# A change to a kernel

A Trainium2 kernel in Tile for eight cores. Each change is traced through the code before it is run; then its result is given, and at the end why.

## The inputs

From the reference program:

~~~python
D_MODEL = 1024
BATCH = 1
SEQ = 256
DEPTH = 2
CTX_LEN = 256
GRID_W = 64
ROPE_BASE = 10000.0
EPS = 1e-6
DA_HEADS = 4
DA_DIM = 64
DA_VDIM = 2 * DA_DIM
Q_BLOCK = 128
SW_HEADS = 8
SW_KV_HEADS = 2
SW_GROUP = SW_HEADS // SW_KV_HEADS
SW_DIM = 64
WINDOW = 128
RT_HEADS = 4
RT_KDIM = 64
RT_VDIM = 128
RT_CHUNK = 128
BRANCH_W = 512
N_BRANCH = 3
SPLIT_SIZES = (
    DA_HEADS * 2 * DA_DIM, DA_HEADS * 2 * DA_DIM, DA_HEADS * DA_VDIM,
    SW_HEADS * SW_DIM, SW_KV_HEADS * SW_DIM, SW_KV_HEADS * SW_DIM,
    RT_HEADS * RT_KDIM, RT_HEADS * RT_KDIM, RT_HEADS * RT_VDIM,
    RT_HEADS * RT_VDIM,
    N_BRANCH * D_MODEL,
)
D_IN = sum(SPLIT_SIZES)
N_EXPERTS = 16
N_GROUPS = 4
EXPERTS_PER_GROUP = N_EXPERTS // N_GROUPS
TOP_K = 2
D_EXPERT = 512
kernel_name = "hybrid_diffusion_trunk_diffattn_swa_retnet_groupmoe"
_drawn_inputs = setup_float32
def setup_float32(seed: int = 0) -> dict:
    key = jax.random.key(0)
    ks = jax.random.split(key, 24)
    nrm = lambda k, shape, s: jax.random.normal(k, shape, jnp.float32) * s
    L, D, E, F = DEPTH, D_MODEL, N_EXPERTS, D_EXPERT
    gamma_logit = jnp.log(2.0 ** (5.0 + jnp.arange(RT_HEADS, dtype=jnp.float32)) - 1.0)
    return {
        "x": nrm(ks[0], (BATCH, SEQ, D), 1.0),
        "c": nrm(ks[1], (BATCH, D), 1.0),
        "ctx": nrm(ks[2], (BATCH, CTX_LEN, D), 1.0),
        "c_ctx": nrm(ks[3], (D,), 1.0),
        "w_ada": nrm(ks[4], (L, D, 6 * D), 0.5 * D ** -0.5),
        "b_ada": nrm(ks[5], (L, 6 * D), 0.01),
        "norm_mix_g": 1.0 + nrm(ks[6], (L, D), 0.05),
        "norm_ffn_g": 1.0 + nrm(ks[7], (L, D), 0.05),
        "w_in": nrm(ks[8], (L, D, D_IN), D ** -0.5),
        "diff_lambda": nrm(ks[9], (L, 4, DA_DIM), 0.1),
        "diff_subln_g": 1.0 + nrm(ks[10], (L, DA_VDIM), 0.05),
        "swa_sink": nrm(ks[11], (L, SW_HEADS), 0.5),
        "ret_decay": gamma_logit + nrm(ks[12], (L, 2, RT_HEADS), 0.1),
        "ret_gn_g": 1.0 + nrm(ks[13], (L, RT_HEADS * RT_VDIM), 0.05),
        "w_branch": nrm(ks[14], (L, N_BRANCH, BRANCH_W, D), BRANCH_W ** -0.5),
        "w_out": nrm(ks[15], (L, D, D), D ** -0.5),
        "router_w": nrm(ks[16], (D, E), D ** -0.5),
        "router_b": nrm(ks[17], (E,), 0.01),
        "w_exp_gate": nrm(ks[18], (L, E, D, F), D ** -0.5),
        "w_exp_up": nrm(ks[19], (L, E, D, F), D ** -0.5),
        "w_exp_down": nrm(ks[20], (L, E, F, D), F ** -0.5),
        "final_g": 1.0 + nrm(ks[21], (D,), 0.05),
    }
def setup_float32(seed=0):
    import zlib
    import numpy as np
    out = dict(_drawn_inputs(seed))
    spreads = {}
    factors = {'swa_sink': 8.0}
    for name, (base, spread) in spreads.items():
        noise = np.random.default_rng([zlib.crc32(name.encode()), seed]).standard_normal(out[name].shape)
        drawn = base * np.exp(spread * noise) if base else spread * noise
        out[name] = jnp.asarray(drawn.astype(out[name].dtype))
    for name, factor in factors.items():
        out[name] = (out[name] * factor).astype(out[name].dtype)
    return out
def setup_inputs():
    return {k: jnp.asarray(v).astype(jnp.bfloat16) for k, v in setup_float32(0).items()}
~~~

## The kernel

This version passes the check below. Parts that the changes do not touch are left out, as marked.

~~~python
import math
import numpy as np
import ml_dtypes
from concourse import mybir, bass
BF = mybir.dt.bfloat16
F32 = mybir.dt.float32
ALU = mybir.AluOpType
AF = mybir.ActivationFunctionType
AX = mybir.AxisListType
G8 = [list(range(8))]
ALLC = ("core_a", "core_b", "hbm")
NBF = ml_dtypes.bfloat16
def input_shard_spec():
    return {
        "w_exp_gate": (None, ALLC, None, None),
        "w_exp_up": (None, ALLC, None, None),
        "w_exp_down": (None, ALLC, None, None),
        "w_out": (None, ALLC, None),
    }
def host_tables():
    t = {}
    eye = np.eye(128, dtype=np.float32)
    rot = np.zeros((128, 128), np.float32)
    for m in range(128):
        if m % 64 < 32:
            rot[m + 32, m] = -1.0
# ... lines 27 to 33 stand in the diff
    cols = np.tile(np.arange(64, dtype=np.float32), 4)
    ang = np.concatenate([rows[:, None] * inv, cols[:, None] * inv], axis=-1).astype(np.float32)
    cos = np.tile(np.cos(ang).T, (4, 1)).astype(np.float32)
    sin = np.tile(np.sin(ang).T, (4, 1)).astype(np.float32)
    t["cr"] = np.concatenate([cos, sin], 1).astype(np.float32)
    lt = np.zeros((128, 16, 4), np.float32)
    for a in range(16):
        lt[:, a, :a % 4] = 1.0
    gp = np.tile(np.array([4, 3, 2, 1], np.float32), (128, 1))
    p = np.arange(128)
    pa, pq = p // 64, p % 16
    tok = pa * 16 + pq
    m4 = (tok[:, None] == tok[None, :]).astype(np.float32) / 1024
    ez = []
    for z in range(2):
        m = np.arange(128) % 64
        ez.append(((m // 32 == z)[None, :] & (tok[:, None] == (m % 32)[None, :])).astype(np.float32) / 1024)
    nh = np.full((128, 4), -0.5, np.float32)
    es = np.zeros((64, 2, 4, 128), np.float32)
    for z in range(2):
        for m in range(128):
            es[z * 32 + tok[m], z, (m // 16) % 4, m] = 1.0
    er = np.zeros((64, 128), np.float32)
    for m in range(128):
        er[(m // 16) % 4, m] = 1.0
    t["es"] = np.concatenate([es.reshape(64, 1024), er], 1).astype(NBF)
    t["cf"] = np.concatenate([eye, m4, ez[0], ez[1], lt.reshape(128, 64), gp, nh], 1).astype(np.float32)
    sf, sb = [], []
    for s in range(2):
        sl = slice(s * 128, s * 128 + 128)
        sf.append(np.concatenate([cos[:, sl], sin[:, sl]], 1))
        qp = s * 128 + np.arange(128)[:, None]
        kp = np.arange(256)[None, :]
        sb.append(np.where(np.abs(qp - kp) <= 128, 0.0, -1e30))
    t["sf"] = np.concatenate(sf, 0).astype(np.float32)
    t["sb"] = np.concatenate(sb, 0).astype(NBF)
    pf = np.zeros((8, 128, 8), np.float32)
# ... lines 71 to 78 left out
def kernel(tc, ins, outs):
    nc = tc.nc
    V, S, P, T, D = nc.vector, nc.scalar, nc.gpsimd, nc.tensor, nc.sync
    tabs = {k: nc.inline_tensor(np.ascontiguousarray(v), name="tb_" + k) for k, v in host_tables().items()}
    from contextlib import ExitStack
    with ExitStack() as es:
# ... lines 85 to 89 left out
        dp = es.enter_context(tc.tile_pool(name="dram", bufs=1, space=bass.MemoryType.DRAM))
# ... lines 91 to 94 left out
        def sm(shape):
            return pp.tile(shape, F32, name="sm", tag="sm", bufs=2)
# ... lines 97 to 101 left out
        def evac(out, in_, eng=None):
# ... lines 103 to 105 left out
            else:
                S.activation(out, in_, AF.Copy)
        vsq = V.snap(V.partition_id() % 2)
        vp2 = V.snap(V.partition_id() * 2)
        vh = V.snap(V.partition_id() // 2)
        ph2 = P.snap((P.partition_id() // 2) * 2)
# ... lines 112 to 114 left out
        st8 = {}
# ... lines 116 to 118 left out
        pfd = [6]
        def pf(out, in_):
            i = D.dma_start(out=out, in_=in_)
            if len(chain) >= pfd[0]:
                tc.add_manual_dep(i.ins, chain[-pfd[0]].ins.name, DEP, reason="bounded prefetch depth")
            if gate_[0] is not None:
                tc.add_manual_dep(i.ins, gate_[0].ins.name, DEP, reason="prefetch window")
                gate_[1] -= 1
                if gate_[1] == 0:
                    gate_[0] = None
            chain.append(i)
        def window(inst, depth):
# ... lines 131 to 139 stand in the diff
            V.tensor_scalar_mul(xh, x, -0.5)
            V.tensor_scalar(yi, yi, -1.0, float(0x5F3759DF), ALU.mult, ALU.add)
            for _ in range(2):
                V.tensor_tensor(w, out, out, ALU.mult)
                V.tensor_tensor(w, w, xh, ALU.mult)
                V.scalar_tensor_tensor(out, w, 1.5, out, ALU.add, ALU.mult)
        svA = cp.tile([32, 128], BF, name="svA")
        S.dma_start(out=svA[0:8, :], in_=ins["c"][0].rearrange("(k p) -> k p", p=128))
        S.dma_start(out=svA[8:16, :], in_=ins["c_ctx"][:].rearrange("(k p) -> k p", p=128))
        sp = cp.tile([128, 8], F32, name="sp")
        cb = cp.tile([128, 512], BF, name="cb")
        S.dma_start(out=cb[:], in_=tabs["cb"][:])
        s128 = sp[:, 4:5]
        ident, rot, tri, slot = cb[:, 0:128], cb[:, 128:256], cb[:, 256:384], cb[:, 384:512]
        def load_adaA(l):
            w = wp.tile([128, 8, 256], BF, name="wadaA", tag="wadaA", bufs=1)
            src = ins["w_ada"][l].rearrange("(k p) c -> p k c", p=128)[:, :, bass.ds(pid * 256, 256)]
# ... lines 157 to 159 left out
        def load_adaB(l):
            w = wp.tile([128, 8, 512], BF, name="wadaB", tag="wadaB", bufs=1)
            src = ins["w_ada"][l].rearrange("(k p) c -> p k c", p=128)[:, :, bass.ds(pid * 512 + 2048, 512)]
# ... lines 163 to 166 left out
        D.dma_start(out=svA[16:18, :], in_=ins["b_ada"][0, bass.ds(pid * 256, 256)].rearrange("(i p) -> i p", p=128))
        D.dma_start(out=svA[18:20, :], in_=ins["norm_mix_g"][0, bass.ds((pid % 4) * 256, 256)].rearrange("(i p) -> i p", p=128))
        xr = ap.tile([64, 1024], BF, name="xr", tag="h1")
        for z in range(2):
            D.dma_start(out=xr[32 * z:32 * z + 32, :], in_=ins["x" if z == 0 else "ctx"][0][bass.ds(pid * 32, 32), :])
        rdk = cp.tile([128, 4, 4], BF, name="rdk")
        D.dma_start(out=rdk[:], in_=ins["ret_decay"][:].rearrange("l f h -> (l f h)").unsqueeze(0).broadcast_to([128, 16]).rearrange("p (a h) -> p a h", h=4))
        D.dma_start(out=sp[:], in_=tabs["pf"][bass.ds(pid * 128, 128), :])
# ... lines 175 to 181 left out
        def small_loads():
            D.dma_start(out=es[:], in_=tabs["es"][:])
            D.dma_start(out=fgr[:], in_=ins["final_g"][:].rearrange("(r f) -> r f", r=4))
            D.dma_start(out=dl[:].rearrange("p l a b -> p (l a b)"),
                        in_=ins["diff_lambda"][:].rearrange("l a b -> (l a b)").unsqueeze(0).broadcast_to([128, 512]))
            D.dma_start(out=snk[:].rearrange("p l h -> p (l h)"), in_=ins["swa_sink"][:].rearrange("l h -> (l h)").unsqueeze(0).broadcast_to([128, 16]))
            D.dma_start(out=hgn[:, 0].rearrange("p l f -> p (l f)"), in_=ins["diff_subln_g"][:].rearrange("l f -> (l f)").unsqueeze(0).broadcast_to([128, 256]))
            for l in range(2):
                D.dma_start(out=hgn[:, 1, l, :], in_=ins["ret_gn_g"][l:l + 1, bass.ds(hq * 128, 128)].broadcast_to([128, 128]))
            D.dma_start(out=rwb[:], in_=ins["router_w"][:].rearrange("(k p) e -> p k e", p=128))
            D.dma_start(out=rb[:], in_=ins["router_b"][:].unsqueeze(0).broadcast_to([128, 16]))
        sv = cp.tile([128, 128], BF, name="sv")
        V.memset(sv[:], 0.0)
        def load_win(l):
# ... lines 196 to 201 left out
            def ld(dst, off, n):
                h = 4 if n > 64 else 8
                for k in range(0, 8, h):
                    pf(dst[:, k:k + h], src[:, k:k + h, bass.ds(off, n)])
# ... lines 206 to 223 left out
            if l == 0:
                rope_tabs()
                st8["rest"] = rest
# ... lines 227 to 229 left out
        def load_mid(l):
            wb = wp.tile([128, 3, 4, 128], BF, name="wb", tag="wb", bufs=1)
            wo = wp.tile([128, 1024], BF, name="wo", tag="wo", bufs=1)
            for b in range(3):
                pf(out=wb[:, b], in_=ins["w_branch"][l, b].rearrange("(k p) c -> p k c", p=128)[:, :, bass.ds(pid * 128, 128)])
# ... lines 235 to 242 left out
        def load_gu(l):
            r = []
            for e in range(2):
                a = ld_exp([128, 8, 512], ins["w_exp_gate"][l, e].rearrange("(k p) c -> p k c", p=128))
                b = ld_exp([128, 8, 512], ins["w_exp_up"][l, e].rearrange("(k p) c -> p k c", p=128))
                r.append((a, b))
# ... lines 249 to 252 left out
        def vecs():
            for l in range(2):
                D.dma_start(out=sv[6 * l:6 * l + 2, :], in_=ins["b_ada"][l, bass.ds(pid * 256, 256)].rearrange("(i p) -> i p", p=128))
                D.dma_start(out=sv[6 * l + 2:6 * l + 6, :], in_=ins["b_ada"][l, bass.ds(pid * 512 + 2048, 512)].rearrange("(i p) -> i p", p=128))
                D.dma_start(out=sv[12 + 6 * l:14 + 6 * l, :], in_=ins["norm_mix_g"][l, bass.ds((pid % 4) * 256, 256)].rearrange("(i p) -> i p", p=128))
                D.dma_start(out=sv[14 + 6 * l:18 + 6 * l, :], in_=ins["norm_ffn_g"][l, bass.ds((pid % 2) * 512, 512)].rearrange("(i p) -> i p", p=128))
# ... lines 259 to 263 left out
        def rope_tabs():
            D.dma_start(out=sf[:], in_=tabs["sf"][bass.ds(sq * 128, 128), :])
            D.dma_start(out=wmask[:], in_=tabs["sb"][bass.ds(sq * 128, 128), :])
# ... lines 267 to 269 left out
        def loads2():
            st8["wB0"] = load_adaB(0)
            vecs()
            D.dma_start(out=cf[:], in_=tabs["cf"][:])
            st8["rest"]()
# ... lines 275 to 277 left out
        idf, m4, ez = cf[:, 0:128], cf[:, 128:256], [cf[:, 256:384], cf[:, 384:512]]
        ltm = cf[:, 512:576].rearrange("p (a b) -> p a b", b=4)
        gpri, nhalf = cf[:, 576:580], cf[:, 580:584]
        ones = cp.tile([128, 128], BF, name="ones")
        P.memset(ones[:], 1.0)
# ... lines 283 to 287 left out
        S.activation(tcd[:], svtA[:, 0:16], AF.Tanh, scale=0.5)
        tc2 = cp.tile([128, 16], F32, name="tc2")
        P.tensor_scalar(tc2[:], tcd[:], 1.0, 0.5, ALU.add, ALU.mult)
        cnd = cp.tile([128, 16], F32, name="cnd")
        P.tensor_tensor(cnd[:], tc2[:], svtA[:, 0:16], ALU.mult)
        cond = cp.tile([128, 2, 2, 8], BF, name="cond")
        P.tensor_copy(cond[:, 0].rearrange("p a b -> p (a b)"), cnd[:])
        P.tensor_tensor(cond[:, 1].rearrange("p a b -> p (a b)"), cnd[:], cond[:, 0].rearrange("p a b -> p (a b)"), ALU.subtract)
        wd = [cp.tile([128, 4, 128], F32, name=f"wd{l}") for l in range(2)]
        dt = ap.tile([128, 2, 128], F32, name="dt", tag="snd0")
        P.iota(dt[:], [[-128, 2], [1, 128]], base=0, channel_multiplier=-1, allow_small_or_imprecise_dtypes=True)
        P.tensor_scalar(dt[:], dt[:], s128, None, ALU.add)
        dm = ap.tile([128, 2, 2, 128], BF, name="dm", tag="ho1")
        nd = ap.tile([128, 2, 2, 128], F32, name="nd", tag="snd1")
        for f in range(2):
            S.activation(nd[:, f], dt[:], AF.Relu, scale=1.0 if f == 0 else -1.0)
            V.tensor_scalar(dm[:, f], dt[:], 1.0 if f == 0 else -1.0, 0.0, ALU.mult, ALU.is_ge)
        def decay_logs():
            rz = cp.tile([128, 4], F32, name="rz")
            V.tensor_copy(rz[:], rdk[:, :, bass.ds(vh, 1)].rearrange("p a h -> p (a h)"))
            ra = cp.tile([128, 4], F32, name="ra")
            S.activation(ra[:], rz[:], AF.Abs)
            S.activation(ra[:], ra[:], AF.Exp, scale=-1.0)
# ... lines 311 to 314 left out
            for it in range(2):
                ey = cp.tile([128, 4], F32, name=f"ey{it}")
                S.activation(ey[:], y[:], AF.Exp)
                n_, d_ = cp.tile([128, 4], F32, name=f"hn{it}"), cp.tile([128, 4], F32, name=f"hd{it}")
                V.tensor_tensor(d_[:], u[:], ey[:], ALU.add)
                V.tensor_tensor(n_[:], u[:], ey[:], ALU.subtract)
                V.reciprocal(d_[:], d_[:])
                V.scalar_tensor_tensor(n_[:], n_[:], 2.0, d_[:], ALU.mult, ALU.mult)
                V.tensor_tensor(y[:], y[:], n_[:], ALU.add)
            V.scalar_tensor_tensor(lg[:], rz[:], 0.0, y[:], ALU.min, ALU.subtract)
# ... lines 325 to 330 left out
        def decay_consts():
            for l in range(2):
                t0 = ap.tile([128, 4, 128], F32, name="t0", tag="mt", bufs=2)
                t1 = ap.tile([128, 4, 128], F32, name="t1", tag="mu", bufs=1)
                f0, f1 = slice(2 * l, 2 * l + 1), slice(2 * l + 1, 2 * l + 2)
                S.activation(t0[:, 0:2], nd[:, 0], AF.Exp, scale=lg[:, f0])
                S.activation(t1[:, 0:2], nd[:, 1], AF.Exp, scale=lg[:, f1])
                S.activation(t0[:, 2:4], dt[:], AF.Exp, scale=lg[:, f0], bias=lg256[:, f0])
                S.activation(t1[:, 2:4], dt[:], AF.Exp, scale=nlg[:, f1], bias=lg256[:, f1])
                pool_(t0[:, 0:2], t0[:, 0:2], dm[:, 0], ALU.mult)
                P.tensor_tensor(t1[:, 0:2], t1[:, 0:2], dm[:, 1], ALU.mult)
                P.tensor_tensor(wd[l][:], t0[:], t1[:], ALU.add)
# ... lines 343 to 351 left out
        def exchange2(ds, ss, pat, kw, sizes=None):
            with tc.collective(replica_groups=G8, shared_outs=ds, sems=len(ds)) as cc:
                for n, (dst, src) in enumerate(zip(ds, ss)):
# ... lines 355 to 357 left out
        def ada_mm(w, nblk, first=None):
            pa = sm([128, nblk, 2, 2])
# ... lines 360 to 365 left out
        def ada_fin(l, pa, nblk, bias, gain, iscol, dstt, dram, nm):
            bt = ap.tile([128, 2, nblk], F32, name=nm + "b", tag=nm + "b")
            V.tensor_scalar(bt[:, 0], bias, sp[:, iscol:iscol + 1], None, ALU.add)
            V.tensor_scalar(bt[:, 1], gain, sp[:, iscol:iscol + 1], sp[:, iscol + 1:iscol + 2], ALU.mult, ALU.add)
            mo = ap.tile([128, nblk, 2], F32, name=nm, tag=nm)
            V.tensor_tensor(mo[:], bt[:, 0].unsqueeze(2).broadcast_to([128, nblk, 2]), pa[:, :, 0, :], ALU.add)
            V.tensor_tensor(mo[:], mo[:], pa[:, :, 1, :], ALU.add)
            V.tensor_tensor(mo[:], mo[:], bt[:, 1].unsqueeze(2).broadcast_to([128, nblk, 2]), ALU.mult)
            dst = dstt[:].rearrange("p m j z -> p (m j z)").rearrange("p (r f) -> p r f", r=8)
            outs_ = [dst]
            if dram is not None:
                pt = sm([8, 2, 128])
# ... lines 378 to 382 left out
                outs_.append(dd)
            with tc.collective(replica_groups=G8, shared_outs=outs_, sems=1) as cc:
                inc = cc.remote_dma_broadcast_einops(dst, mo[:].rearrange("p i z -> p (i z)"), remote_sem=cc.sems[0], repeat="R p f -> S p R f")
                if dram is not None:
                    inc += cc.remote_dma_broadcast_einops(dd, rows[0:nblk], remote_sem=cc.sems[0], repeat="R i z p -> S z R i p")
                cc.wait_inc(cc.sems[0], inc, acquire=outs_)
        natB = [None, None]
        def load_nat(l):
            nb = 2 - l
            n = wp.tile([128, nb, 4, 256], F32, name="natB", tag="natB", bufs=1)
            src = dB[l][0:nb, :].rearrange("z (m r f) -> r z m f", m=4, r=4)
            for a in range(2):
                for r in range(4):
                    D.dma_start(out=n[a * 64 + r * 16:a * 64 + r * 16 + 16].rearrange("p z m f -> p (z m) f"),
                                in_=src[r].rearrange("z m f -> (z m) f").unsqueeze(0).broadcast_to([16, 4 * nb, 256]))
            natB[l] = n
        def load_natA():
            n = wp.tile([128, 2, 2, 256], F32, name="natA", tag="natA", bufs=1)
            src = dA1[:].rearrange("z (m r f) -> r z m f", m=2, r=4)
            for a in range(2):
                for r in range(4):
                    D.dma_start(out=n[a * 64 + r * 16:a * 64 + r * 16 + 16].rearrange("p z m f -> p (z m) f"),
                                in_=src[r].rearrange("z m f -> (z m) f").unsqueeze(0).broadcast_to([16, 4, 256]))
# ... lines 406 to 425 left out
        xo = cp.tile([128, 2, 256], F32, name="xo")
# ... lines 427 to 431 left out
        fg = cp.tile([128, 256], BF, name="fg")
# ... lines 433 to 452 left out
        def pool_(*a):
            after(P.tensor_tensor(*a), anchor["h1"])
        def small_consts():
# ... lines 456 to 458 left out
            V.tensor_reduce(ls[:].rearrange("p (a b) -> p a b", a=2), lt1[:], AX.X, ALU.add)
            le = cp.tile([128, 2, 2], F32, name="le")
            S.activation(le[:].rearrange("p a b -> p (a b)"), ls[:], AF.Exp)
            P.tensor_tensor(lam[:], le[:, :, 0], le[:, :, 1], ALU.subtract)
            lam_init = [0.8 - 0.6 * math.exp(-0.3 * l) for l in range(2)]
            for l in range(2):
                P.tensor_scalar(lam[:, l:l + 1], lam[:, l:l + 1], lam_init[l], 0.0, ALU.add, ALU.add)
                P.tensor_scalar(gsub[:, l, :], hgn[:, 0, l, :], 1.0 - lam_init[l], 0.0, ALU.mult, ALU.add)
            P.tensor_scalar(nlam[:], lam[:], -1.0, 0.0, ALU.mult, ALU.add)
            P.tensor_copy(skf[:], snk[:, :, bass.ds(ph2, 2)])
            P.tensor_scalar(nsk[:], skf[:], -1.0, 0.0, ALU.mult, ALU.add)
        rwz = [None, None]
        csb = [None, None]
        def router_consts(l):
            nb = 2 - l
            w = cp.tile([128, 2, 8, 16], F32, name=f"rwz{l}")
            pl = sm([64, 16])
            for z in range(nb):
                V.tensor_tensor(w[:, z], rw[:], modB[l][:, 2, :, z:z + 1].broadcast_to([128, 8, 16]), ALU.mult)
                for j in range(8):
                    T.matmul(pl[32 * z:32 * z + 32, :], modB[l][:, 1, j, z:z + 1].broadcast_to([128, 32]), rw[:, j, :], start=(j == 0), stop=(j == 7))
            c = cp.tile([64, 16], F32, name=f"csb{l}")
            V.tensor_copy(c[0:32 * nb], pl[0:32 * nb])
            rwz[l], csb[l] = w, c
        def mixers(l, hx, hooks):
            nb = 2 - l
            wk, wq, wv, wc, wg = win[l]
            ho = [ap.tile([128, 8, 128], BF, name=f"ho{z}", tag=f"ho{z}") for z in range(nb)]
            for z in range(nb):
                hoi = V.tensor_copy(ho[z][:], hx[z][:, :, bass.ds(vsq * 128, 128)])
# ... lines 489 to 505 left out
            qr = [ap.tile([128, 3, 128], BF, name=f"qr{z}", tag=f"qr{z}") for z in range(nb)]
            def queries(z):
                pq = big([128, 3, 128])
                for i, (c0, c1) in enumerate(((0, 128), (128, 256), (256, 320))):
                    for k in range(8):
                        T.matmul(pq[0:c1 - c0, i, :], wq[:, k, c0:c1], ho[z][:, k, :], start=(k == 0), stop=(k == 7))
                V.tensor_scalar_mul(qr[z][:, 0:2, :], pq[:, 0:2, :], 0.125)
                S.activation(qr[z][0:64, 2, :], pq[0:64, 2, :], AF.Copy, scale=0.125)
            def rope(raw, tab, np_, n):
                pr = sm([128, 256])
# ... lines 516 to 522 left out
                V.tensor_tensor(v1, raw, tab[0:np_, 0, :].unsqueeze(1).broadcast_to([np_, m, w]), ALU.mult)
                V.tensor_tensor(v2, pr[0:np_, 0:n].rearrange("p (m w) -> p m w", m=m), tab[0:np_, 1, :].unsqueeze(1).broadcast_to([np_, m, w]), ALU.mult)
                anchor["v"] = V.tensor_tensor(raw, v1, v2, ALU.add)
# ... lines 526 to 544 left out
            so = [ap.tile([128, 3, 128], BF, name=f"so{z}", tag=f"so{z}") for z in range(nb)]
            oall = [ap.tile([128, 8, 384], BF, name=f"oall{z}", tag=f"oall{z}") for z in range(nb)]
            cgs = ap.tile([128, 2, 128], F32, name="cgs", tag="cgs")
            def scores(z, br):
# ... lines 549 to 557 left out
                for m in range(2):
                    if br == 0:
                        T.matmul(ps[m], qr[z][m * 64:(m + 1) * 64, 0, :], kr[m * 64:(m + 1) * 64, 0, off:off + n], start=True, stop=True, skip_group_check=True)
                    else:
                        T.matmul(ps[m], qr[z][0:64, 1 + m, :], kr[0:64, 1, off:off + n], start=True, stop=(z == 1), skip_group_check=True)
                        if z == 0:
                            T.matmul(ps[m][:, 0:256], ident, wmask[:], start=False, stop=True, skip_group_check=True)
                    if z == 0 or br == 0:
                        V.tensor_reduce(st[:, m:m + 1], ps[m], AX.X, ALU.max, negate=True)
                        if br == 1:
                            V.tensor_tensor(st[:, m:m + 1], st[:, m:m + 1], nsk[:, l, m:m + 1], ALU.min)
                        S.activation(p[:, m, 0:n], ps[m], AF.Exp, bias=st[:, m:m + 1], accum_out=st[:, 2 + m:3 + m])
                if z == 1 and br == 1:
                    V.tensor_reduce(st[:, 0:2], b[:], AX.X, ALU.max, negate=True)
                    if br == 1:
                        V.tensor_tensor(st[:, 0:2], st[:, 0:2], nsk[:, l, :], ALU.min)
                    for m in range(2):
                        S.activation(p[:, m, 0:n], ps[m], AF.Exp, bias=st[:, m:m + 1], accum_out=st[:, 2 + m:3 + m])
                if br == 1:
                    V.tensor_tensor(st[:, 4:6], st[:, 0:2], skf[:, l, :], ALU.add)
                    S.activation(st[:, 4:6], st[:, 4:6], AF.Exp)
                    V.tensor_tensor(st[:, 2:4], st[:, 2:4], st[:, 4:6], ALU.add)
                    V.reciprocal(st[:, 4:6], st[:, 2:4])
                else:
                    V.reciprocal(st[:, 4:6], st[:, 2:4])
                    V.tensor_scalar(st[:, 5:6], st[:, 5:6], st[:, 2:3], nlam[:, l:l + 1], ALU.mult, ALU.mult)
                    V.scalar_tensor_tensor(p[:, 0, 0:n], p[:, 1, 0:n], st[:, 5:6], p[:, 0, 0:n], ALU.mult, ALU.add)
# ... lines 585 to 601 left out
            def out_da_ret(z, p, st, sT):
# ... lines 603 to 605 left out
                po = sm([128, 2, 128])
# ... lines 607 to 615 left out
                jk = ap.tile([128, 128], BF, name="djk", tag="djk", bufs=2)
                S.activation(jk[:], po[:, 0, :], AF.Square, scale=va[:, 3:4], accum_out=va[:, 2:3])
                rsqrt(va[:, 4:6], va[:, 1:3], 2, 1e-6)
# ... lines 619 to 622 left out
                V.tensor_scalar(rn[:], po[:, 1, :], va[:, 0:1], va[:, 4:5], ALU.subtract, ALU.mult)
                V.scalar_tensor_tensor(on[:, 1, :], rn[:], 0.5, cgs[:, z, :], ALU.mult, ALU.mult)
                return on
            def out_sw(z, p, st):
                kts = kt_of(z)
                n = len(kts)
                po = sm([128, 2, 64])
# ... lines 630 to 634 left out
                V.tensor_tensor(on[:], po[:], st[:, 4:6].unsqueeze(2).broadcast_to([128, 2, 64]), ALU.mult)
# ... lines 636 to 642 left out
            def ret_gate():
                pcg = big([128, 512])
                for z in range(nb):
                    for k in range(8):
                        T.matmul(pcg[:, z * 128:(z + 1) * 128], ho[z][:, k, :], wc[:, k, :], start=(k == 0), stop=(k == 7))
                cgt = ap.tile([128, 256], F32, name="cgt", tag="cgt")
                Q = nb * 128
                S.activation(cgt[:, 0:Q], pcg[:, 0:Q], AF.Tanh, scale=0.5)
                V.scalar_tensor_tensor(cgs[:].rearrange("p a b -> p (a b)")[:, 0:Q], cgt[:, 0:Q], 1.0, pcg[:, 0:Q], ALU.add, ALU.mult)
                V.tensor_tensor(cgs[:, 0:nb, :], cgs[:, 0:nb, :], hgn[:, 1, l, :].unsqueeze(1).broadcast_to([128, nb, 128]), ALU.mult)
            gt = ap.tile([128, 3, nb, 256], F32, name="gt", tag="hN")
            def gate(b, z):
# ... lines 655 to 657 left out
                S.activation(gt[:, b, z, :], pg[:, 0:256], AF.Tanh, scale=0.5)
            yT = [ap.tile([128, 2, 8, 16], BF, name=f"yT{z}", tag=f"yT{z}") for z in range(nb)]
            def merge(z):
                acc = [ap.tile([128, 256], F32, name=f"acc{b}", tag=f"acc{b}", bufs=1) for b in range(3)]
                for b in range(3):
# ... lines 663 to 665 left out
                    V.scalar_tensor_tensor(acc[b][:], gt[:, b, z, :], 1.0, pb[:, 0:256], ALU.add, ALU.mult)
                    if b == 1:
                        V.tensor_tensor(acc[0][:], acc[0][:], acc[1][:], ALU.add)
                V.tensor_tensor(yT[z][:].rearrange("p a r q -> p r a q"), acc[0][:].rearrange("p (r a q) -> p r a q", r=8, a=2),
                                acc[2][:].rearrange("p (r a q) -> p r a q", r=8, a=2), ALU.add)
# ... lines 671 to 680 left out
            if nb == 2:
# ... lines 682 to 689 left out
            if nb == 2:
# ... lines 691 to 694 left out
            if nb == 2:
# ... lines 696 to 701 left out
            exchange2([o[:] for o in oall], [o[:].rearrange("p b n -> p (b n)") for o in so], "R p f -> S p R f", "repeat")
# ... lines 703 to 705 left out
            if nb == 2:
                merge(1)
                sn.append(proj(1))
            return a2a(sn)
        def send_tile(z):
            return ap.tile([128, 2, 1024], BF, name=f"snd{z}", tag=f"snd{z}")
        def a2a(snds):
            rcv = [ap.tile([128, 8, 256], BF, name=f"rcv{z}", tag=f"h{z}") for z in range(len(snds))]
            exchange2([x[:] for x in rcv], [x[:].rearrange("p a (r f) -> p (a r) f", r=4) for x in snds], "R (S q) b f -> S (b q) R f", "rearrange", sizes={"q": 16})
            return rcv
        def residual(l, z, rcv, m):
            pr = big([128, 512])
            for r in range(8):
                T.matmul(pr[:, 0:256], ident, rcv[:, r, :], start=(r == 0), stop=(r == 7))
# ... lines 720 to 746 stand in the diff
                T.transpose(pt[:, jj, :], ho[:, z, jj * 128:(jj + 1) * 128], ident)
            hT = ap.tile([128, 8, 32], BF, name="hT", tag="hT", bufs=2)
            for jj in range(2):
                evac(hT[:, jj:8:2, :].rearrange("p r (a q) -> p a r q", a=2), pt[:, jj, :].rearrange("p (a r q) -> p a r q", a=2, r=4))
            return hT[:]
        def logits(l, z, pl):
            pt = trp([128, 2, 128], F32)
            for jj in range(2):
                T.transpose(pt[:, jj, :], xo[:, z, jj * 128:(jj + 1) * 128], idf)
            xT = ap.tile([128, 8, 32], F32, name="xT", tag="sT", bufs=2)
            for jj in range(2):
                evac(xT[:, jj:8:2, :].rearrange("p r (a q) -> p a r q", a=2), pt[:, jj, :].rearrange("p (a r q) -> p a r q", a=2, r=4))
            for j in range(8):
                T.matmul(pl[32 * z:32 * z + 32, :], xT[:, j, :], rwz[l][:, z, j, :], start=(j == 0), stop=(j == 7))
        def router(l, sc):
            n = 64 // (l + 1)
            A = lambda nm, f: ap.tile([64, f], F32, name=nm, tag=nm)
            V.tensor_scalar_add(sc[0:n], sc[0:n], 1.0)
            V.reciprocal(sc[0:n], sc[0:n])
            bi = A("r_bi", 16)
            V.tensor_tensor(bi[0:n], sc[0:n], rb[0:n], ALU.add)
            v = bi[0:n].rearrange("p (g a) -> p g a", g=4)
# ... lines 769 to 778 stand in the diff
            V.scalar_tensor_tensor(bs[0:n], cnt[0:n], 2.0, bi[0:n], ALU.is_lt, ALU.mult)
            gs = A("r_gs", 4)
            V.tensor_reduce(gs[0:n], bs[0:n].rearrange("p (g a) -> p g a", g=4), AX.X, ALU.add)
            ws = A("r_ws", 16)
            V.scalar_tensor_tensor(ws[0:n], cnt[0:n], 2.0, sc[0:n], ALU.is_lt, ALU.mult)
            gm = A("r_gm", 2)
# ... lines 785 to 796 stand in the diff
            CAP = 112 if l == 0 else 96
            T_ = nb * 32
            A = nb * 2
            N = nb * 256
# ... lines 801 to 814 stand in the diff
            with tc.collective(replica_groups=G8, shared_outs=[hN[:, 0:A, :], ca[:, 0:A, :]], sems=2) as cc:
                i0 = 0
                for z in range(nb):
                    i0 += cc.remote_dma_broadcast_einops(hN[:, 2 * z:2 * z + 2, :].rearrange("p a (r f) -> p (a r) f", r=4), hn[:, z, :], remote_sem=cc.sems[0],
                                                         repeat="R (b q) f -> S (R q) b f", sizes={"q": 16})
# ... lines 820 to 844 stand in the diff
                win[1] = load_win(1)
                mid[1] = load_mid(1)
            def one_pass(base):
                Sg = ap.tile([128, 4, 2, CAP], BF, name="Sg", tag="p00")
                if base:
                    posb = ap.tile([128, 4, 2], F32, name="posb", tag="posb")
                    V.tensor_scalar_add(posb[:, 0:A], pos[:, 0:A], -float(base))
# ... lines 852 to 865 stand in the diff
                    for jj in range(2):
                        j = 2 * j2 + jj
                        for a in range(A):
                            T.matmul(pg[:, jj, 0:2 * CAP], hN[:, a, j * 128:(j + 1) * 128], Sg[:, a].rearrange("p e s -> p (e s)"), start=(a == 0), stop=(a == A - 1))
                    evac(hg[:, 2 * j2:2 * j2 + 2, :], pg[:, :, 0:2 * CAP])
                he = ap.tile([128, 2, 4, CAP], BF, name="he", tag="kr")
                eo = ap.tile([128, 2, 1024], BF, name="eo", tag="oall1")
                swT = ap.tile([128, 2, 512], BF, name="swT", tag="vs")
                for e in range(2):
                    wa, wu, _ = ew[l][e]
                    pg, pu = big([128, 4, 128]), big([128, 4, 128])
                    for (w, p) in ((wa, pg), (wu, pu)):
                        for f in range(4):
                            for k in range(8):
                                T.matmul(p[:, f, 0:CAP], w[:, k, f * 128:(f + 1) * 128], hg[:, k, e * CAP:(e + 1) * CAP], start=(k == 0), stop=(k == 7))
                    t = ap.tile([128, 4, CAP], F32, name="mt", tag="mt", bufs=2)
                    g2 = pg[:, :, 0:CAP]
                    S.activation(t[:], g2, AF.Tanh, scale=0.5)
# ... lines 884 to 889 stand in the diff
                    pt = trp([128, 4, 128])
                    for a in range(A):
                        T.transpose(pt[0:CAP, a, :], Sg[:, a, e, :], ident)
                    evac(swT[0:CAP, e, 0:N], pt[0:CAP, 0:A].rearrange("p a b -> p (a b)"))
                for e in range(2):
                    for hf_ in range(2):
                        pd = big([128, 512])
                        for f in range(4):
                            T.matmul(pd[0:CAP, :], he[:, e, f, :], ew[l][e][2][:, f, hf_ * 512:(hf_ + 1) * 512], start=(f == 0), stop=(f == 3))
                        if hf_:
                            V.tensor_scalar(eo[0:CAP, e, hf_ * 512:(hf_ + 1) * 512], pd[0:CAP, :], wsl[0:CAP, e:e + 1], None, ALU.mult)
                        else:
                            S.activation(eo[0:CAP, e, hf_ * 512:(hf_ + 1) * 512], pd[0:CAP, :], AF.Copy, scale=wsl[0:CAP, e:e + 1])
                for a in range(A):
                    for f in range(2):
                        pw = big([128, 512])
                        for e in range(2):
                            T.matmul(pw[:], swT[0:CAP, e, a * 128:(a + 1) * 128], eo[0:CAP, e, f * 512:(f + 1) * 512], start=(e == 0), stop=(e == 1))
                        dst = snd[a // 2][:, a % 2, f * 512:(f + 1) * 512]
                        if base:
                            V.tensor_tensor(dst, dst, pw[:], ALU.add)
# ... lines 911 to 914 left out
            V.tensor_reduce(cf1[:], pc[:], AX.X, ALU.max)
            V.tensor_copy(ci[:], cf1[:])
            one_pass(0)
            if l == 0:
                st8["natA"] = load_natA()
            cv = nc.values_load(ci[0:1, 0:1], min_val=0, max_val=512, skip_runtime_bounds_check_because="a count of at most 512 tokens")
            with tc.If(cv > CAP):
                for b in range(1, (N + CAP - 1) // CAP):
                    one_pass(CAP * b)
            return a2a(snd)
        def hook_adaB0():
# ... lines 926 to 928 left out
            pa = ada_mm(st8["wB0"], 4, anchor["pe"])
# ... lines 930 to 933 left out
            st8["wA"], st8["wB"] = load_adaA(1), load_adaB(1)
        def hook_router0():
            router_consts(0)
        def ada1(first):
            pa = ada_mm(st8["wA"], 2, first)
            ada_fin(1, pa, 2, svt[:, 6:8], svt[:, 18:20], 0, modA[1], dA1, "moA")
            pa = ada_mm(st8["wB"], 4, first)
            ada_fin(1, pa, 4, svt[:, 8:12], svt[:, 20:24], 2, modB[1], dB[1], "moB")
            router_consts(1)
        def hook_consts():
            decay_consts()
            small_consts()
        hooks = [(hook_adaB0, hook_router0, hook_consts), (lambda: None, lambda: None, lambda: None)]
        for l in range(2):
# ... lines 948 to 968 stand in the diff
            for c in range(2):
                for a in range(2):
                    inc[c] += cc.remote_dma_broadcast_einops(fall[c][a * 16:a * 16 + 16], fo[a * 64 + c * 32:a * 64 + c * 32 + 32, :], remote_sem=cc.sems[c], repeat="R (r q) f -> S q R (r f)", sizes={"q": 16})
            for c in range(2):
                cc.wait_inc(cc.sems[c], inc[c], acquire=[fall[c][:]])
        for c in range(2):
            (D if c == 0 else S).dma_start(out=outs[0][0].rearrange("(r p) d -> p r d", p=32)[:, :, c * 512:(c + 1) * 512], in_=fall[c][:])
~~~

## The check

Each version is built for the chip and then run in the instruction-level simulator with its race detector on. The run must end, and the outputs must be finite and agree with the reference within bounds. A version can fail by a data race, a semaphore race, a deadlock, NaN or inf, wrong values, a read of memory that it has not written, or a refusal by the build. The simulator fills memory that was never written with NaN and refuses most reads of bytes that still belong to an earlier tile. Tile gives a tile its slot at its first write; tiles of one tag take their slots in the order in which the code first writes them, while other ready work may be reordered; a deadlock over slots is found when the kernel is built.

## Change 1, to the kernel above

~~~diff
--- before.py
+++ after.py
@@ -27,7 +27,7 @@
         else:
             rot[m - 32, m] = 1.0
     tri = (np.arange(128)[:, None] < np.arange(128)[None, :]).astype(np.float32)
-    slot = np.tile(np.arange(128, dtype=np.float32), (128, 1))
+    slot = np.tile(np.arange(1, 129, dtype=np.float32), (128, 1))
     t["cb"] = np.concatenate([eye, rot, tri, slot], 1).astype(NBF)
     inv = (10000.0 ** (-np.arange(16, dtype=np.float32) / np.float32(16))).astype(np.float32)
     rows = np.repeat(np.arange(4, dtype=np.float32), 64)
@@ -131,9 +131,9 @@
             pfd[0] = depth
             gate_[0], gate_[1] = inst, depth
         def rsqrt(out, in_, n, eps, scale=1.0):
-            x = ap.tile([128, 64], F32, name="nx", tag="nx", bufs=2)[:, 0:n]
-            xh = ap.tile([128, 64], F32, name="nh", tag="nh", bufs=2)[:, 0:n]
-            w = ap.tile([128, 64], F32, name="nw", tag="nw", bufs=2)[:, 0:n]
+            x = ap.tile([128, 64], F32, name="nx", tag="nx", bufs=1)[:, 0:n]
+            xh = ap.tile([128, 64], F32, name="nh", tag="nh", bufs=1)[:, 0:n]
+            w = ap.tile([128, 64], F32, name="nw", tag="nw", bufs=1)[:, 0:n]
             V.tensor_scalar(x, in_, scale, eps, ALU.mult, ALU.add)
             yi = out.bitcast(mybir.dt.int32)
             V.tensor_scalar(yi, x.bitcast(mybir.dt.int32), 1, None, ALU.arith_shift_right)
@@ -720,27 +720,22 @@
             t = ap.tile([128, 256], F32, name="rt", tag="rt", bufs=2)
             V.tensor_tensor(t[:], pr[:, 0:256], natB[l][:, z, m, :], ALU.mult)
             V.tensor_tensor(xo[:, z, :], xo[:, z, :], t[:], ALU.add)
-        def stats(z, tok, pool=True):
-            ssp = ap.tile([128, 1], F32, name="ssp", tag="ssp", bufs=2)
+        def stats_mm(pn, z, ssp, n, tok):
             jk = ap.tile([128, 256], BF, name="sjk", tag="sjk", bufs=2)
-            S.activation(jk[:], xo[:, z, :], AF.Square, accum_out=ssp[:])
-            n = 2 if tok else 1
-            pn = sm([128, 2])
-            T.matmul(pn[:, 0:1], m4, ssp[:], start=True, stop=True)
+            S.activation(jk[:], xo[:, z, :], AF.Square, accum_out=ssp[:, z:z + 1])
+            T.matmul(pn[:, z:z + 1], m4, ssp[:, z:z + 1], start=True, stop=True, skip_group_check=True)
             if tok:
-                T.matmul(pn[:, 1:2], ez[z], ssp[:], start=True, stop=True)
-            w = ap.tile([128, 2], F32, name="stw", tag="stw", bufs=2)
-            r = ap.tile([128, 2], F32, name="str", tag="str", bufs=2)
-            if not pool:
-                rsqrt(r[:, 0:n], pn[:, 0:n], n, 1e-6)
-                return r
+                T.matmul(pn[:, n:n + 1], ez[z], ssp[:, z:z + 1], start=(z == 0), stop=(z == n - 1), skip_group_check=True)
+        def stats_fin(pn, n):
+            w = ap.tile([128, 3], F32, name="stw", tag="stw")
+            rr = ap.tile([128, 3], F32, name="str", tag="str")
             V.tensor_scalar_add(w[:, 0:n], pn[:, 0:n], 1e-6)
-            P.tensor_tensor(r[:, 0:n], w[:, 0:n], nhalf[:, 0:n], ALU.pow)
-            return r
-        def norm_mod(z, r, gs, sh, ho, E=None):
-            t = ap.tile([128, 256], F32, name="nt", tag="rt", bufs=2)
-            V.scalar_tensor_tensor(t[:], xo[:, z, :], r[:, 0:1], gs, ALU.mult, ALU.mult)
-            (E or V).tensor_tensor(ho[:, z, :], t[:], sh, ALU.add)
+            P.tensor_tensor(rr[:, 0:n], w[:, 0:n], nhalf[:, 0:n], ALU.pow)
+            return rr
+        def pre_scale(z, gs):
+            t = ap.tile([128, 256], F32, name="nt", tag="nt", bufs=2)
+            V.tensor_tensor(t[:], xo[:, z, :], gs, ALU.mult)
+            return t
         def gather_h(z, ho):
             pt = trp([128, 2, 128])
             for jj in range(2):
@@ -769,10 +764,9 @@
             gtm = ap.tile([64, 16, 4], F32, name="r_gt", tag="r_gt")
             eqm = ap.tile([64, 16, 4], F32, name="r_eq", tag="r_eq")
             a_, b_ = v.unsqueeze(2).broadcast_to([n, 4, 4, 4]), v.unsqueeze(3).broadcast_to([n, 4, 4, 4])
-            V.tensor_tensor(gtm[0:n].rearrange("p (g i) j -> p g i j", g=4), a_, b_, ALU.is_gt)
-            V.tensor_tensor(eqm[0:n].rearrange("p (g i) j -> p g i j", g=4), a_, b_, ALU.is_equal)
-            V.tensor_tensor(eqm[0:n], eqm[0:n], ltm[0:n], ALU.mult)
-            V.tensor_tensor(gtm[0:n], gtm[0:n], eqm[0:n], ALU.add)
+            V.tensor_tensor(gtm[0:n].rearrange("p (g i) j -> p g i j", g=4), a_, b_, ALU.subtract)
+            V.scalar_tensor_tensor(eqm[0:n], gtm[0:n], 0.0, ltm[0:n], ALU.is_equal, ALU.mult)
+            V.scalar_tensor_tensor(gtm[0:n], gtm[0:n], 0.0, eqm[0:n], ALU.is_gt, ALU.add)
             cnt = A("r_cnt", 16)
             V.tensor_reduce(cnt[0:n], gtm[0:n], AX.X, ALU.add)
             bs = A("r_bs", 16)
@@ -785,12 +779,9 @@
             V.tensor_reduce(gm[0:n, 0:1], gs[0:n], AX.X, ALU.max)
             V.scalar_tensor_tensor(gs[0:n], gs[0:n], gm[0:n, 0:1], gpri[0:n], ALU.is_equal, ALU.mult)
             V.tensor_reduce(gm[0:n, 1:2], gs[0:n], AX.X, ALU.max)
+            cw = ap.tile([64, 16], F32, name="r_cb", tag="r_cb")
             g1 = gs[0:n].unsqueeze(2).broadcast_to([n, 4, 4])
-            V.scalar_tensor_tensor(ws[0:n].rearrange("p (g a) -> p g a", g=4), g1, gm[0:n, 1:2], ws[0:n].rearrange("p (g a) -> p g a", g=4), ALU.is_equal, ALU.mult)
-            V.tensor_reduce(gm[0:n, 0:1], ws[0:n], AX.X, ALU.add)
-            V.reciprocal(gm[0:n, 0:1], gm[0:n, 0:1])
-            cw = ap.tile([64, 16], F32, name="r_cb", tag="r_cb")
-            V.tensor_scalar_mul(cw[0:n], ws[0:n], gm[0:n, 0:1])
+            V.scalar_tensor_tensor(cw[0:n].rearrange("p (g a) -> p g a", g=4), g1, gm[0:n, 1:2], ws[0:n].rearrange("p (g a) -> p g a", g=4), ALU.is_equal, ALU.mult)
             return cw
         def moe(l, rcvs):
             nb = 2 - l
@@ -801,14 +792,19 @@
             pl = sm([64, 16])
             hn = ap.tile([128, 2, 256], BF, name="hn", tag="hn")
             sc = ap.tile([64, 16], F32, name="r_sc", tag="r_sc")
+            ssp = ap.tile([128, 2], F32, name="ssp", tag="ssp")
+            pn = sm([128, 3])
+            xg = []
             for z in range(nb):
                 residual(l, z, rcvs[z], 0)
-                r = stats(z, True, z == nb - 1)
+                stats_mm(pn, z, ssp, nb, True)
                 logits(l, z, pl)
-                zp = slice(32 * z, 32 * z + 32)
-                V.scalar_tensor_tensor(sc[zp], pl[zp], r[zp, 1:2], csb[l][zp], ALU.mult, ALU.add)
-                S.activation(sc[zp], sc[zp], AF.Exp, scale=-1.0)
-                norm_mod(z, r, natB[l][:, z, 2, :], natB[l][:, z, 1, :], hn)
+                xg.append(pre_scale(z, natB[l][:, z, 2, :]))
+            rr = stats_fin(pn, nb + 1)
+            V.scalar_tensor_tensor(sc[0:T_], pl[0:T_], rr[0:T_, nb:nb + 1], csb[l][0:T_], ALU.mult, ALU.add)
+            S.activation(sc[0:T_], sc[0:T_], AF.Exp, scale=-1.0)
+            for z in range(nb):
+                V.scalar_tensor_tensor(hn[:, z, :], xg[z][:], rr[:, z:z + 1], natB[l][:, z, 1, :], ALU.mult, ALU.add)
             cw = router(l, sc)
             hN = ap.tile([128, 4, 1024], BF, name="hN", tag="hN", bufs=1)
             ca = ap.tile([128, 4, 16], F32, name="ca", tag="ca")
@@ -820,25 +816,29 @@
                 i1 = cc.remote_dma_broadcast_einops(ca[:, 0:A, :], cw[0:T_, :], remote_sem=cc.sems[1], repeat="R (a q) f -> S (R q) a f", sizes={"q": 16})
                 cc.wait_inc(cc.sems[0], i0, acquire=[hN[:, 0:A, :]])
                 cc.wait_inc(cc.sems[1], i1, acquire=[ca[:, 0:A, :]])
+            own = ca[:, 0:A, bass.ds(vp2, 2)]
+            pre = ap.tile([128, 4, 2], BF, name="pre", tag="pre")
+            w2i = V.tensor_scalar(pre[:, 0:A], own, 0.0, None, ALU.is_gt)
+            sel = ap.tile([128, 4, 2], F32, name="selm", tag="selm")
+            V.tensor_scalar(sel[:, 0:A], own, 0.0, None, ALU.is_gt)
+            pq = sm([128, 4, 2])
+            pqi = T.matmul(pq[:, 0:A, :], tri, pre[:, 0:A, :], start=True, stop=False, skip_group_check=True)
+            for a in range(A - 1):
+                T.matmul(pq[:, a + 1:A, :], ones[:], pre[:, a:a + 1, :].broadcast_to([128, A - 1 - a, 2]), start=False, stop=(a == A - 2), skip_group_check=True)
+            pos = ap.tile([128, 4, 2], F32, name="pos", tag="pos")
+            V.scalar_tensor_tensor(pos[:, 0:A], pq[:, 0:A], 1.0, sel[:, 0:A], ALU.add, ALU.mult)
+            pc = sm([128, 2])
+            for a in range(A):
+                T.matmul(pc[:], ones[:], pre[:, a, :], start=(a == 0), stop=(a == A - 1))
+            wsum = ap.tile([128, 4], F32, name="wsum", tag="wsum")
+            whl = ap.tile([128, 4, 2, 2], BF, name="whl", tag="whl")
             w2 = ap.tile([128, 4, 2], F32, name="w2", tag="w2")
-            w2i = V.tensor_copy(w2[:, 0:A, :], ca[:, 0:A, bass.ds(vp2, 2)])
-            sel = ap.tile([128, 4, 2], F32, name="selm", tag="selm")
-            V.tensor_scalar(sel[:, 0:A], w2[:, 0:A], 0.0, None, ALU.is_gt)
-            whl = ap.tile([128, 4, 2, 2], BF, name="whl", tag="whl")
-            V.tensor_copy(whl[:, 0:A, :, 0], w2[:, 0:A])
-            V.tensor_tensor(whl[:, 0:A, :, 1], w2[:, 0:A], whl[:, 0:A, :, 0], ALU.subtract)
-            pre = ap.tile([128, 2, 5, 2], BF, name="pre", tag="pre")
-            V.memset(pre[:, 1, 0, :], 0.0)
-            V.tensor_copy(pre[:, 0, 0:A, :], sel[:, 0:A])
-            for a in range(A):
-                V.tensor_tensor(pre[:, 1, a + 1, :], pre[:, 1, a, :], sel[:, a, :], ALU.add)
-            pq = sm([128, 5, 2])
-            pqi = T.matmul(pq[:, 0:A, :], tri, pre[:, 0, 0:A, :], start=True, stop=False)
-            T.matmul(pq[:, 0:A, :], ones[:], pre[:, 1, 0:A, :], start=False, stop=True)
-            pos = ap.tile([128, 4, 2], F32, name="pos", tag="pos")
-            V.tensor_copy(pos[:, 0:A], pq[:, 0:A])
-            pc = sm([128, 2])
-            T.matmul(pc[:], ones[:], pre[:, 1, A, :], start=True, stop=True)
+            def weights():
+                V.tensor_reduce(wsum[:, 0:A], ca[:, 0:A, :], AX.X, ALU.add)
+                V.reciprocal(wsum[:, 0:A], wsum[:, 0:A])
+                V.tensor_tensor(w2[:, 0:A], own, wsum[:, 0:A].unsqueeze(2).broadcast_to([128, A, 2]), ALU.mult)
+                V.tensor_copy(whl[:, 0:A, :, 0], w2[:, 0:A])
+                V.tensor_tensor(whl[:, 0:A, :, 1], w2[:, 0:A], whl[:, 0:A, :, 0], ALU.subtract)
             snd = [send_tile(z) for z in range(nb)]
             if l == 0:
                 window(w2i, 3)
@@ -852,14 +852,9 @@
                 else:
                     posb = pos
                 for a in range(A):
-                    for e in range(2):
-                        V.tensor_scalar(Sg[:, a, e, :], slot[:, 0:CAP], posb[:, a, e:e + 1], sel[:, a, e:e + 1], ALU.is_equal, ALU.mult)
-                pws = sm([128, 2, 2])
-                for e in range(2):
-                    for a in range(A):
-                        T.matmul(pws[0:CAP, e, :], Sg[:, a, e, :], whl[:, a, e, :], start=(a == 0), stop=(a == A - 1))
-                wsl = ap.tile([128, 2], F32, name="wsl", tag="wsl")
-                V.tensor_reduce(wsl[0:CAP, :], pws[0:CAP], AX.X, ALU.add)
+                    V.tensor_tensor(Sg[:, a], slot[:, 0:CAP].unsqueeze(1).broadcast_to([128, 2, CAP]), posb[:, a, :].unsqueeze(2).broadcast_to([128, 2, CAP]), ALU.is_equal)
+                if base == 0:
+                    weights()
                 hg = ap.tile([128, 8, 2 * CAP], BF, name="hg", tag="oall0")
                 for j2 in range(4):
                     pg = big([128, 2, 256])
@@ -884,6 +879,12 @@
                     u = ap.tile([128, 4, CAP], F32, name="mu", tag="mu", bufs=1)
                     V.scalar_tensor_tensor(u[:], t[:], 1.0, g2, ALU.add, ALU.mult)
                     V.scalar_tensor_tensor(he[:, e], u[:], 0.5, pu[:, :, 0:CAP], ALU.mult, ALU.mult)
+                pws = sm([128, 2, 2])
+                for e in range(2):
+                    for a in range(A):
+                        T.matmul(pws[0:CAP, e, :], Sg[:, a, e, :], whl[:, a, e, :], start=(a == 0), stop=(a == A - 1))
+                wsl = ap.tile([128, 2], F32, name="wsl", tag="wsl")
+                V.tensor_reduce(wsl[0:CAP, :], pws[0:CAP], AX.X, ALU.add)
                 if base == 0 and l == 0:
                     ada1(pqi)
                 for e in range(2):
@@ -948,21 +949,25 @@
             nb = 2 - l
             rc = mixers(l, hx, hooks[l])
             rc = moe(l, rc)
+            pn = sm([128, 3])
+            ssp = ap.tile([128, 2], F32, name="ssp", tag="ssp")
+            natA = st8["natA"]
+            xg = []
             for z in range(nb):
                 residual(l, z, rc[z], 3)
+                stats_mm(pn, z, ssp, nb, False)
+                xg.append(pre_scale(z, natA[:, z, 1, :] if l == 0 else fg[:]))
+            rr = stats_fin(pn, nb)
             if l == 0:
                 load_nat(1)
-                natA = st8["natA"]
                 hn = ap.tile([128, 2, 256], BF, name="hn", tag="hn")
                 hx = []
                 for z in range(2):
-                    r = stats(z, False, z == 1)
-                    norm_mod(z, r, natA[:, z, 1, :], natA[:, z, 0, :], hn)
+                    V.scalar_tensor_tensor(hn[:, z, :], xg[z][:], rr[:, z:z + 1], natA[:, z, 0, :], ALU.mult, ALU.add)
                     hx.append(gather_h(z, hn))
                 hx = gather_hT(hx)
-        r = stats(0, False)
         fo = ap.tile([128, 256], BF, name="fo", tag="hn")
-        V.scalar_tensor_tensor(fo[:], xo[:, 0, :], r[:, 0:1], fg[:], ALU.mult, ALU.mult)
+        V.tensor_scalar(fo[:], xg[0][:], rr[:, 0:1], None, ALU.mult)
         fall = [wp.tile([32, 8, 512], BF, name=f"fall{c}", tag="we", bufs=6) for c in range(2)]
         with tc.collective(replica_groups=G8, shared_outs=[f[:] for f in fall], sems=2) as cc:
             inc = [0, 0]
~~~

### Trace

1. Hunks in order.
 - `slot` now holds 1..128.
 - `rsqrt` scratch tags nx, nh, nw drop to one buffer.
 - `stats`/`norm_mod` become `stats_mm` (matmuls into a shared PSUM tile `pn`), `stats_fin` (one rsqrt for all columns) and `pre_scale` (tag nt, 2 buffers).
 - `router` compares by subtraction and no longer normalises `cw`.
 - `moe` makes `pn = sm([128, 3])` and `ssp` [128,2] ahead of the z loop, and finishes both z together.
 - Selection uses `own`, `pre`, `pq` and `pc`; the weights move into `weights()`.
 - `Sg` is built by one is_equal per a; `pws`/`wsl` move after the expert loop.
 - The end of the layer uses the same statistics with `tok` False; `fo` reads `xg[0]` and `rr`.

2. Slot numbering. `pos = (pq + 1) * sel`, so a selected token has 1, 2, ... and an unselected one has 0. `slot[:, 0:CAP]` holds 1..112 (l=0) or 1..96 (l=1), all exact in bf16. Position 0 matches nothing. On a later pass `posb = pos - base`, so an unselected token is negative and again matches nothing, while token CAP+1 becomes 1. Dropping the `sel` factor from `Sg` is sound.

3. Prefix counts. For l=0, A=4. The `tri` matmul with start=True covers columns 0:4 of `pq`. Then a=0 adds `ones` times `pre[0]` to columns 1:4, a=1 to 2:4, a=2 to 3:4. Column 3 gets blocks 0, 1 and 2, as required. No start=True follows the first one in that bank, so every later matmul finds its bits set and adds. For l=1, A=2: one addition into column 1. `pc` is another sm tile with a single group. Correct.

4. rsqrt at one buffer. x, xh and w are written and read on Vector within one call, and no tile is held across calls. The second call's first write only waits for Vector's earlier reads. No cycle.

5. sm slots. The tag has two buffers. In moe, `pn` is written first at z=0 and `pl` next in `logits`. No third sm tile is needed until both are read by `stats_fin` and the `sc` line; `residual` uses big, `logits` uses trp. Afterwards come `pq` and `pc`, then `pws`, which `wsl` drains before `ada1` needs sm. This closes without a deadlock.

6. Accumulation inside `pn`, l=0, n=nb=2. The lines are `T.matmul(pn[:, z:z + 1], m4, ssp[:, z:z + 1], start=True, stop=True, ...)` and `T.matmul(pn[:, n:n + 1], ez[z], ..., start=(z == 0), stop=(z == n - 1), ...)`. All three columns are 12 bytes of one bank, and each output covers 128 partitions, thus all four quadrants. On TensorE, in issue order:
 - z=0, column 0, start: bits of the bank cleared, column 0 written and set.
 - z=0, column 2, start: bits cleared again, column 2 written and set. Column 0 keeps its data.
 - z=1, column 1, start: bits of the whole bank cleared, column 2's included. Column 1 set.
 - z=1, column 2, no start: is its bit set? The Trainium skill's PSUM page says a first matmul clears the bits over the whole 2 KiB bank on the quadrants it writes, and that a matmul without the flag overwrites where the bit is clear. The bit is clear, so column 2 is overwritten.

7. Could the order save it? Both z=1 matmuls depend on the same `ssp[:, 1:2]`, and column 1 stands first in the code. Matmuls complete in program order per the TensorE page. `skip_group_check=True` silences a check and does not change the flags. No printed edge puts the z=1 column 2 matmul ahead of the clear.

8. What is lost? `ez[z]` has nonzero columns only for m with (m % 64) // 32 == z. So `ez[1]` gives exact 0 for rows 0..31, and the z=0 mean square of those rows is overwritten by 0. Rows 32..63 hold the right z=1 value. In `stats_fin`, rows 0..31 of column 2 become 0 + 1e-6, and the power -0.5 gives 1000 where about 1/rms belongs.

9. Where does 1000 go? `V.scalar_tensor_tensor(sc[0:T_], pl[0:T_], rr[0:T_, nb:nb + 1], csb...)` multiplies the raw logits of the 32 z=0 rows. The `pl` values come from `xo` against `rw` of spread D^-0.5 with a gain, so they are of order one with both signs. `sc` is therefore of order ±1000. Then `S.activation(sc, sc, AF.Exp, scale=-1.0)` takes exp of several hundred for nearly half of the 512 entries. The fp32 limit is near 88, so the results are inf.

10. Do the infs reach the output? `V.tensor_scalar_add` keeps inf and `V.reciprocal` gives 0, so `sc` after the router's first two lines is about 0 or 1. `bi` is then finite, and the subtraction in `gtm` has no inf minus inf. Experts are chosen among saturated scores ordered only by `rb`, so the routing of the x tokens is wrong too. If nothing stopped at the inf, the output would be finite and wrong. The inf itself stands in `sc` on the way, before any output.

11. Remaining router and weights. (difference == 0) * `ltm` plus (difference > 0) equals the old rank. `wsum` sums the 16 unnormalised weights of a token, which are only its group's two selected, and `own * 1/wsum` is the old normalised weight. `whl` is written by `weights()` at base 0 before `pws` reads it, and later passes reuse it. `pre` is 0/1 in bf16, and its columns 0:A are written before `tri` and `ones` read them. `own` is read only by Vector, whose register `vp2` indexes it.

12. Layer end. `tok` is False there, so each column is a complete single matmul; a later start clears bits but not data, and columns 0 and 1 both read right. In moe at l=1, n=1: column 0, then column 1 with start=True, no accumulation. `xg` holds two nt tiles with two buffers, read by `hn` before the next pair. `fo` reads `xg[0]` of l=1, scaled by `fg`. `nhalf` has 4 columns and n is at most 3. `P.tensor_tensor` touches only SBUF: `w`, `nhalf` and `rr`. All legal.

13. Weighing. The only fault found is the z=1 start in `pn`, certain on every schedule of the printed order, on layer 0 alone. Its first visible effect is overflow of the router's Exp to inf; wrong routing and wrong outputs follow after it. The forecast is inf on the way, with plain wrong values as the alternative if intermediate infs are tolerated.

Verdict before the run: it produces NaN or inf (chance of passing: 4 in 100).

### Result

The version produced NaN or inf.

~~~text
concourse.bass_interp.WorkerFailure: Worker process crashed during simulation: 1 (exit code 1), 2 (exit code 1), 3 (exit code 1), 4 (exit code 1), 5 (exit code 1), 6 (exit code 1), 7 (exit code 1), 8 (exit code 1)
Worker 1 raised bass_rust.NonfiniteError: dt.float32@r_sc_1075_set:[[16, 64], [1, 16]]_acted has 252 nonfinite elements, 24.609375%
(The other workers' errors are in this exception's `raised`, and on stderr.)
~~~

## Trying a fix

Steps 6 to 9 of the trace found this fault. The message shows `r_sc` after Exp with 252 nonfinite of 64 x 16 = 1024 elements, close to half of the 512 in the 32 z=0 rows. The repair must keep column 2's bit set through z=1; column 1 needs no start of its own.

~~~diff
--- before.py
+++ after.py
@@ -724,5 +724,5 @@
             jk = ap.tile([128, 256], BF, name="sjk", tag="sjk", bufs=2)
             S.activation(jk[:], xo[:, z, :], AF.Square, accum_out=ssp[:, z:z + 1])
-            T.matmul(pn[:, z:z + 1], m4, ssp[:, z:z + 1], start=True, stop=True, skip_group_check=True)
+            T.matmul(pn[:, z:z + 1], m4, ssp[:, z:z + 1], start=(z == 0), stop=True, skip_group_check=True)
             if tok:
                 T.matmul(pn[:, n:n + 1], ez[z], ssp[:, z:z + 1], start=(z == 0), stop=(z == n - 1), skip_group_check=True)
~~~

The two z=0 starts leave only column 2's bit set. Column 1 then finds its bit clear and overwrites, and the second `ez` product is added to column 2. At the layer end column 1 overwrites likewise. The new reliance is that z=1's matmul follows z=0's in the Tensor queue, as the code writes them. A numerical fault hidden by the early stop is the larger remaining risk; the other accumulations recount correctly. Chance of passing: 84 in 100.

The patched version passed the check.

The pass confirms that dropping the z=1 start in `m4`'s matmul lets the x rows keep their mean square; the patched version was not run on a chip. The patch cures the fault and gives up no printed part of the change. "The repair must keep column 2's bit set through z=1" is too strong: issuing both `ez` matmuls after column 1's start, in `stats_mm`, would also serve.

## Why change 1 failed

The deciding rule is on the Trainium skill's PSUM page: a start clears the written bits of its whole bank on the quadrants it writes, so no start may fall inside another column's accumulation group there. Before the change `stats` made a `pn` for each z, and each of its columns was one complete matmul. A later start then cleared bits that no matmul still needed, and left the data.

On a chip the harm is real: the printed start flags and that measured trn2 rule give the same overwrite, so the x tokens are routed by saturated scores. The checker's stop at inf only shows it early.

The trace in hindsight. The forecast was right, and by the true cause. Step 6 decided it, and steps 8 and 9 carried it to the overflow in `sc`, the tile that the message names. The result settles where the failure is met first; what the outputs would have been had the run gone on is not run. Step 5's slot count and step 11's weights stand unchanged in the patched version, and its pass supports them.

To carry over. When separate PSUM tiles are merged into columns of one bank, list the matmuls in issue order and check that no start=True that writes a quadrant of another column's accumulation group falls between that group's first and last matmul, above all where `skip_group_check=True` is set.
